# A change to a kernel

A Trainium2 kernel in raw Bass. Each change is traced through the code before it is run; then its result is given, and at the end why.

## The inputs

From the reference program:

~~~python
D_MODEL = 1024
BATCH = 1
SEQ = 256
DEPTH = 2
HEAD_DIM = 64
N_HEADS = D_MODEL // HEAD_DIM
N_HEADS_A = N_HEADS // 4
N_HEADS_B = N_HEADS // 4
N_HEADS_C = N_HEADS - N_HEADS_A - N_HEADS_B
WIDTH_A = N_HEADS_A * HEAD_DIM
WIDTH_B = N_HEADS_B * HEAD_DIM
WIDTH_C = N_HEADS_C * HEAD_DIM
DIFF_DIM = HEAD_DIM // 2
ROPE_THETA = 500000.0
ROPE_FRACTION = 4
Q_BLOCK = 128
MOBA_BLOCK = 256
MOBA_TOPK = 3
MOBA_Q_CHUNK = 32
DILATED_PATTERNS = ((128, 1), (512, 4), (2048, 16))
SW_BLOCK = 128
D_FF = ((8 * D_MODEL // 3 + 255) // 256) * 256
CONV_WIDTH = 3
EPS = 1e-6
NEG_INF = -1e30
DEPTH_2 = 1
SSM_WIDTH = D_MODEL // 2
SSM_GROUP = 16
SSM_GROUPS = SSM_WIDTH // SSM_GROUP
SSM_STATE = 64
DT_MIN = 1e-3
DT_MAX = 1e-1
ATTN_HEADS = 8
ATTN_KV_HEADS = 2
ATTN_WIDTH = ATTN_HEADS * HEAD_DIM
IDX_HEADS = 8
IDX_DIM = 32
TOPK_MAX = 256
ROPE_THETA_2 = 10000.0
NEG_BIG = -1e30
PEER_HEADS = 8
PEER_KEYS = 128
PEER_EXPERTS = PEER_KEYS * PEER_KEYS
PEER_KEY_DIM = 128
PEER_TOPK = 16
def setup_inputs(seed=0):
    out = dict(first_inputs(seed))
    for name, value in second_inputs(seed + 1).items():
        if name != "x":
            out[name + "_2"] = value
    return out
def setup_inputs(seed=0):
    import zlib
    import numpy as np
    out = dict(_drawn_inputs(seed))
    spreads = {}
    factors = {'a_re_2': 200.0,
     'norm_f_g_2': 22.961,
     'a_im_2': 32.4,
     'log_dt_2': 34.992,
     'b_re_2': 35.432,
     'b_im_2': 35.992,
     'c_re_2': 38.952,
     'c_im_2': 38.976}
    for name, (base, spread) in spreads.items():
        noise = np.random.default_rng([zlib.crc32(name.encode()), seed]).standard_normal(out[name].shape)
        drawn = base * np.exp(spread * noise) if base else spread * noise
        out[name] = __import__('jax').numpy.asarray(drawn.astype(out[name].dtype))
    for name, factor in factors.items():
        out[name] = (out[name] * factor).astype(out[name].dtype)
    return out
~~~

## The kernel

This version passes the check below. Parts that the changes do not touch are left out, as marked.

~~~python
import math
from contextlib import ExitStack
import numpy as np
import concourse.bass as bass
from concourse import mybir
F32 = mybir.dt.float32
F32R = mybir.dt.float32r
I32 = mybir.dt.int32
U32 = mybir.dt.uint32
BF16 = mybir.dt.bfloat16
ALU = mybir.AluOpType
ACTF = mybir.ActivationFunctionType
# ... lines 13 to 25 left out
K_ID, K_IOTA, K_MC, K_MD, K_CA, K_SA, K_CI, K_SI, K_INV, K_T = 0, 128, 256, 768, 1280, 1344, 1408, 1440, 1472, 1484
# ... lines 27 to 40 left out
        for ev in events:
            self.values[ev] = self.n
        return self.sem
class Engine:
    def __init__(self, e, counting):
        self.e, self.counting, self.met = e, counting, {}
    def wait_ge(self, signal, *events):
        if not events:
            value = signal.n
        elif self.counting:
            value = 0
        else:
            value = max(signal.values[ev] for ev in events)
        if value > self.met.get(signal.name, 0):
            self.met[signal.name] = value
            self.e.wait_ge(signal.sem, value)
# ... lines 57 to 68 left out
def program(nc, x_d, pos_d, consts_d, smalls_d, win_d, wout_d, wup_d, wdown_d, rows_d, wu_d, wqkv_d, wqk_d, wga_d, wsm_d,
            wglu_d, wsu_d, wau_d, wout2_d, wpq_d, keys_d, ut_d, vt_d, out_d, spill_d):
    with ExitStack() as ctx:
# ... lines 72 to 84 left out
        con_s = scoped(early, "con", K_W - 128)
        sml_s = scoped(early, "sml", S_W)
        tab_s = scoped(early, "tab", 8192)
# ... lines 88 to 103 left out
        gates = scoped(sc_2, "gates", 4096)[:, :].rearrange("p (t n) -> p t n", t=2)
        proj = scoped(sc_2, "proj", 2128)[:, :].rearrange("p (t n) -> p t n", t=2)
# ... lines 106 to 123 left out
        pe_out, act_out, dve_out, pool_out = [signal(n) for n in ("pe_out", "act_out", "dve_out", "pool_out")]
# ... lines 125 to 128 left out
        signals = [pe_out, act_out, dve_out, pool_out, act_hi, dve_lo, pool_lo, x0_in, x1_in, pos_in, id_in, con_in, sml_in, wsb_in, wsc_in,
# ... lines 130 to 165 left out
        held, halves_of, before, halved = [], [], {}, {}
# ... lines 167 to 182 left out
        for i in range(n_units):
            if i < 6:
                lower.append("pd"[i % 2])
            elif first["ut"] <= i < first["ut"] + J_GATE:
                lower.append("p")
            elif first["ut"] <= i < first["vt"]:
                lower.append("d")
            elif i in (first["win", 1] + 1, first["win", 1] + 3):
                lower.append("d")
            elif any(u <= i < u + 4 for u in normed):
                lower.append("p")
            elif i >= first["ut"]:
                lower.append("dp"[i % 2])
            elif i >= first["wpq"]:
                lower.append("dp"[i % 2])
            elif i >= first["wglu"]:
                lower.append("p")
            else:
# ... lines 201 to 203 left out
                elif first["wdown", L] <= i < first["wdown", L] + 6:
                    lower.append("p")
                elif first["wdown", L] + 6 <= i < first["wdown", L] + NTILE:
# ... lines 207 to 229 left out
        cosT = tab_s[:, 0:4096].rearrange("p (n t) -> p n t", n=16)
        sinT = tab_s[:, 4096:8192].rearrange("p (n t) -> p n t", n=16)
        tab_half = [tab_s[:, :].rearrange("p (a n t) -> p a n t", a=2, n=16)[:, :, 8 * i:8 * i + 8, :] for i in range(2)]
# ... lines 233 to 237 left out
        def con(c, n):
            return con_s[:, c - 128:c - 128 + n]
# ... lines 240 to 243 left out
        iota = con(K_IOTA, 128)
        maskC = con(K_MC, 512).rearrange("p (t k) -> p t k", t=2)
        maskD = con(K_MD, 512).rearrange("p (t k) -> p t k", t=2)
# ... lines 247 to 272 left out
        qk_cols = [768 * g + 128 * j for g in range(4) for j in range(4)]
        view = [qkv[:, :, 768 * g:768 * g + 512].rearrange("p t (u d) -> p t u d", d=32 if g == DIFF else 64) for g in range(4)]
        out_bank = {DIFF: (4, 7), DIL0: (4, 4), DIL1: (7, 7), CAUSAL: (4, 4)}
        maps1 = []
        for t in range(2):
            for u in range(8):
                o = 32 * (u % 4)
                maps1.append((t + 1, qkT[o:o + 32, u // 4, tcols(t)], qkT[o:o + 32, 2 + u // 4, 0:128 * t + 128],
                              [qkv[:, k, 512 + 64 * (u // 2):576 + 64 * (u // 2)] for k in range(2)],
                              maskC[:, t, 0:128 * t + 128], 32 ** -0.5, out_bank[DIFF][t], 64 * u, DIFF))
        for g in (DIL0, DIL1, CAUSAL):
            if g == CAUSAL:
                maps1 += [None] * NB
            for t in range(2):
                for h in range(4):
                    o = 64 * (h % 2)
                    maps1.append((t + 1, qkT[o:o + 64, 4 * g + h // 2, tcols(t)], qkT[o:o + 64, 4 * g + 2 + h // 2, 0:128 * t + 128],
                                  [qkv[:, k, 768 * g + 512 + 64 * h:768 * g + 576 + 64 * h] for k in range(2)],
                                  (maskC if g == CAUSAL else maskD)[:, t, 0:128 * t + 128], 0.125, out_bank[g][t], 256 * t + 64 * h, g))
        N_ATT = len(maps1)
        OPENING, L_EXPS = (0, 8, 10, 12, 13), (9, 11)
        STATES = (9, 10, 11)
        def held_by(maps, i):
            while i >= NB:
                i -= NB
                if maps[i]:
                    return i
            return None
        def score_bank(i):
            return i % 2 if i < 32 else 3 * (i % 2)
        def turn_bank(c):
            return 2 + c // 2 % 2 if c < 32 else 2
        def pair_of(maps, c):
            return [i for i in (c, c + 1) if 0 <= i < len(maps) and maps[i]]
        def turned_pair(maps, buf, c):
            n = 128 * maps[c][0]
            return [a.rearrange("p (i k) -> p i k", i=2)[:, :, 0:n] for a in
                    (buf[:, 2048 + 256 * (c % NB):2560 + 256 * (c % NB)], banks[turn_bank(c)][:, :])]
        att2 = tab_s[:, 0:3072]
        kk_s, ki_s = tab_s[:, 4096:4608], tab_s[:, 4608:4864]
        rel = [sel_s[:, 0:1024].rearrange("p (h s) -> p h s", h=8), tab_s[:, 0:2048].rearrange("p (h s) -> p h s", h=8)]
        sc = [sel_s[:, 1024 + 256 * t:1280 + 256 * t] for t in range(2)]
        mask2 = [sel_s[:, 1536 + 256 * t:1792 + 256 * t] for t in range(2)]
        ya = tab_s[:, 3072:4096].rearrange("p (t n) -> p t n", t=2)
        ropeQ_tmp = [gates[:, 0, 1024:1664], gates[:, 1, 1024:1664], tab_s[:, 0:640], tab_s[:, 4096:4736]]
        ropeI_tmp = [gates[:, 0, 1664:1952], gates[:, 1, 1664:1952], tab_s[:, 640:928], tab_s[:, 4736:5024]]
        N_ROPE, N_REL = 2, 7
        Q_TURNS = {(3, 1): (8, 6), (3, 2): (0, 2), (4, 0): (4, )}
        idx_of = [(t, h) for t in range(2) for h in range(4)]
        IDX = {(4, 0): 0, (4, 1): 2, (5, 0): 4, (5, 1): 6}
        CHOICE = {8: 2, 9: 4, 10: 3, 11: 3, 12: 3, 13: 3, 14: 3, 15: 3}
        C_GATES, C_GLU, C_WSU, C_WAU = (0, 2), 4, (6, 8, 12, 14), 16
        gt2 = ssb[:, 0:1024].rearrange("p (c t) -> p c t", c=4)
        Bb = [ssb[:, 512 * j:512 * j + 512].rearrange("p (n c) -> p n c", n=16) for j in range(2)]
        Br = [ssb[:, 1024 + 512 * j:1536 + 512 * j].rearrange("p (n c) -> p n c", n=16) for j in range(2)]
        tmpb = ssb[:, 2048:2560].rearrange("p (n c) -> p n c", n=16)
        Cr, nCi = cw[:, 0:512], cw[:, 512:1024]
        nCr = gy[:, 2:4, :].rearrange("p i t -> p (i t)")
        prod, *turned_z = [a.rearrange("p (a b t) -> p a b t", a=2, b=2) for a in (ssb[:, 0:1024], ssb[:, 1024:2048], ssv[:, 512:1536])]
        w_in, z = [a.rearrange("p (a t) -> p a t", a=2) for a in (ssb[:, 2048:2560], ssv[:, 0:512])]
        dsk = sml(S_DSK, 4)
        kk2 = kk_s.rearrange("p (t h r d) -> p t h r d", t=2, h=2, r=2)
        ki4 = ki_s.rearrange("p (t r d) -> p t r d", t=2, r=4)
        srcs2 = [proj[:, :, 128 * j:128 * j + 128] for j in range(4)]
        srcs2 += [kk_s.rearrange("p (t c) -> p t c", t=2)[:, :, 128 * j:128 * j + 128] for j in range(2)]
        srcs2 += [proj[:, :, 768 + 128 * j:896 + 128 * j] for j in range(2)]
        srcs2 += [ki_s.rearrange("p (t c) -> p t c", t=2)]
        maps2 = []
        for t in range(2):
            for h in range(8):
                o = 64 * (h % 2)
                maps2.append((t + 1, qT2[o:o + 64, h // 2, tcols(t)], qT2[o:o + 64, 4 + h // 4, 0:128 * t + 128],
                              [proj[:, k, 640 + 64 * (h // 4):704 + 64 * (h // 4)] for k in range(2)],
                              mask2[t][:, 0:128 * t + 128], 0.125, 4 + t, 64 * h, t))
        H = H_s[:, :].rearrange("p (j t) -> p j t", j=128)
        R_AT = 16800
        assert R_AT >= K_W - 128 + S_W + 8192 + 6144
        r_at = [R_AT]
        def RT(n):
            r_at[0] += n
            assert r_at[0] <= 32768
            return H_s[:, r_at[0] - n:r_at[0]]
        pqT = RT(4096).rearrange("p (n t) -> p n t", n=16)
        S = RT(4096).rearrange("p (t n c) -> p t n c", t=2, n=16)
        v16 = RT(256).rearrange("p (n k) -> p n k", n=16)
        i16 = RT(256).bitcast(U32).rearrange("p (n k) -> p n k", n=16)
        if16 = RT(256).rearrange("p (n k) -> p n k", n=16)
        tops = RT(128).rearrange("p (h k) -> p h k", h=8)
        pos = RT(128).bitcast(U32).rearrange("p (h k) -> p h k", h=8)
        pa, pb = RT(128), RT(128)
        pau, pbu = RT(128).bitcast(U32), RT(128).bitcast(U32)
        gt = RT(128).rearrange("p (h k) -> p h k", h=8)
# ... lines 365 to 396 left out
        def sp(q):
            q.e.dma_start(x[:, 1, :], x_d[:, 1, :]).then_inc(x1_in.up("x"), 16)
            for i in range(n_units):
# ... lines 400 to 402 left out
                elif j is not None:
# ... lines 404 to 410 left out
        def pe(p):
# ... lines 412 to 458 left out
            def by_tokens(tag, units, n_slabs, cw, nu, kper, off, ready, empties, of=range(8), skew=(), between=None, at=(0, 1), whole=hTw):
                for n in range(n_slabs):
# ... lines 461 to 464 left out
                    for h, t in order:
# ... lines 466 to 485 left out
                        elif t:
# ... lines 487 to 557 left out
            for L in range(DEPTH):
# ... lines 559 to 566 left out
                def qk_turned(js, of=(0, 1)):
                    for j in js:
                        b = rot(of)
                        claim(b)
                        p.wait_ge(pool_out if j // 4 else dve_out, ("rope", L, j // 4))
# ... lines 572 to 596 left out
                def out_unit(j, halves, between=()):
                    n, h = WOUT[j]
                    i = first["wout", L] + j
                    for t in halves:
# ... lines 601 to 611 left out
                        elif t:
# ... lines 613 to 663 left out
                for f, t in down_order:
# ... lines 665 to 667 left out
                    for n in range(2):
# ... lines 669 to 671 left out
                        p.wait_ge(pool_out, ("y", L, f))
# ... lines 673 to 678 left out
                        elif t and n:
# ... lines 680 to 700 left out
                p.wait_ge(dve_out, "Br")
                for i in range(4):
                    m = p.e.transpose(banks[b][:, i * 128:(i + 1) * 128], Br[j][:, 4 * i:4 * i + 4, :].rearrange("p n c -> p (n c)"), ids[:, :])
                m.then_inc(pe_out.up(("BT", j)), 1)
                bank_of["BT", j] = b
                emptied[b] = (act_out if j else dve_out, ("BT", j))
            low, side = [0, 1, 2, 3], (2, 3)
            def gates_projected():
                low[:] = [0, 1]
                yield from by_tokens("wga", of_kind["g"], 3, 512, 4, 2, 0, ready_whole(("n", 2)), lambda n, t: (act_out, ("ev", "wga", n, t)), of=low)
                yield from by_tokens("wga3", of_kind["g"][12:], 1, 512, 4, 2, 0, ready_whole(("n", 2)), lambda n, t: (act_out, ("ev", "wga", 3, t)), of=(5, 6))
            fill = {"q": by_tokens("wqkv", of_kind["q"], 2, 512, 4, 2, 0, ready_whole(("n", 2)), lambda n, t: (act_out, ("ev", "wqkv", n, t)), of=low),
                    "k": by_tokens("wqk", of_kind["k"], 1, 40, 1, 8, 0, ready_whole(("n", 2)), lambda n, t: (act_out, ("ev", "wqk", n, t)), of=low),
                    "g": gates_projected()}
            def state_in(m):
                pair = (2 * m, 2 * m + 1)
                for n in pair:
                    claim(4 + n % 2)
                p.wait_ge(dve_out, ("BT", 0))
                p.wait_ge(act_out, ("BT", 1), ("ev", "u", m // 2))
                for j in range(2):
                    for n in pair:
                        b, o = 4 + n % 2, 32 * (n % 4)
                        s = mm(banks[b][:, 256 * j:256 * j + 256], [(BT[o:o + 32, j, n // 4, :], uT[o:o + 32, n // 4, :])])
                        if j == 1:
                            s.then_inc(pe_out.up(("bu", n)), 1)
                            bank_of["bu", n] = b
                            emptied[b] = (dve_out, ("prod", n))
            def state_out(m):
                pair = (2 * m, 2 * m + 1)
                yb = 6 + m // 2 % 2
                if m % 2 == 0:
                    claim(yb)
                p.wait_ge(dve_out, "nCi")
                p.wait_ge(pool_out, ("prod", 2 * m + 1))
                for j, (l, a, b) in enumerate(((Cr, 0, 0), (nCr, 1, 1), (nCi, 0, 1), (nCi, 1, 0))):
                    for n in pair:
                        o = 32 * (n % 4)
                        s = p.e.matmul(banks[yb][o:o + 32, 0:256], l[:, 32 * n:32 * n + 32], turned_z[n % 2][:, a, b, :], start=j == 0, stop=j == 3, tile_position=(0, o))
                        if j == 3:
                            s.then_inc(pe_out.up(("ys", n)), 1)
                bank_of["ys", m // 2] = yb
                emptied[yb] = (dve_out, ("gy", m // 2))
# ... lines 744 to 752 stand in the diff
                        m = p.e.transpose(banks[b][:, s * 256 + t * 128:s * 256 + t * 128 + 128], srcs2[j + s][:, t, :], ids[:, :])
                m.then_inc(pe_out.up(("qT2", j)), 1)
                bank_of["qT2", j] = b
                emptied[b] = (act_out, ("qT2", j))
            def index_scores(i):
                pair = (i, i + 1)
                at = [rot(side), rot(side)]
                for b in at:
                    claim(b)
                p.wait_ge(act_out, ("qT2", 6), ("qT2", 8))
                for s in range(2):
                    for i, b in zip(pair, at):
                        t, h = idx_of[i]
                        nk, o = 128 * t + 128, 32 * h
                        m = mm(banks[b][:, nk * s:nk * s + nk], [(qT2[o:o + 32, 6 + s, tcols(t)], qT2[o:o + 32, 8, 0:nk])])
                        if s:
                            m.then_inc(pe_out.up(("idx", i)), 1)
                            bank_of["idx", i] = b
                            emptied[b] = (act_out, ("rel", i))
            state_in(0)
            for m in range(8):
                for f, kind in enumerate(FILL[m]):
                    if kind == "u":
                        input_unit((m + 1) // 2, low if m < 2 else side)
                    else:
                        next(fill[kind])
                    for j in Q_TURNS.get((m, f), ()):
                        queries_turned(j)
                    if (m, f) in IDX:
                        index_scores(IDX[m, f])
                if m < 7:
                    state_in(m + 1)
                    state_out(m)
            next(fill["g"])
            next(fill["g"])
            state_out(7)
            def glu(n):
                i, b = first["wglu"] + n, 7 - n
                unit(i)
                claim(b)
                p.wait_ge(act_out, "gelu")
                for c in range(2):
                    m = mm(banks[b][:, 256 * c:256 * c + 256], [(unit_whole(i, k, 4, tcols(c)), gy[:, k, :]) for k in range(4)])
# ... lines 796 to 798 left out
            def attention_up(t, n):
                b = 2 * t + n
                for h in range(2):
# ... lines 802 to 813 left out
                    elif t:
# ... lines 815 to 825 left out
            def me_turned(t):
                turned("me", gates, 8, (t, ), lambda t, q: (dve_out, ("me", 1, t)))
# ... lines 828 to 853 left out
            for t, n in ((0, 26), (1, 7)):
                turned(("f", 2), gates[:, :, 1024:2048], 8, (t, ), lambda t, q: (dve_out, ("nrm", ("f", 2), t, q)), of=[b for b in range(8) if b != spare])
# ... lines 856 to 896 left out
            def down(js):
                for t in range(2):
                    for j in js:
# ... lines 900 to 903 left out
                        for n in range(2):
# ... lines 905 to 911 left out
                            elif n and j == 127:
# ... lines 913 to 931 left out
        def act(a):
# ... lines 933 to 937 left out
            def stream_up_to(last):
                while at[0] <= last:
                    u = at[0]
                    at[0] += 1
                    if plan[u][2]:
# ... lines 943 to 945 left out
                        a.e.activation(high_of(u), raw_of(u), ACTF.Copy).then_inc(act_hi.up(("hi", u)), 1)
            def do(out, src, f, ev, **kw):
                a.e.activation(out, src, f, **kw).then_inc(act_out.up(ev), 1)
# ... lines 949 to 965 left out
            def turned(st, ts, nq):
                for t in ts:
                    for k, n in parts(st, 0, nq):
                        a.wait_ge(pe_out, ("T", st, t, k))
                        do(hTh[:, k:k + n, tcols(t)], quad(ps("T", st, t, k), n), ACTF.Copy, ("hTh", st, t, k))
# ... lines 971 to 977 left out
            def weights_copied(tag, maps, buf, c):
                if pair_of(maps, c) and c // 2 % 2:
                    a.wait_ge(pe_out, ("eT", tag, c))
                    do(*turned_pair(maps, buf, c), ACTF.Copy, ("eTc", tag, c))
# ... lines 982 to 987 left out
            load(con_s[:, :], consts_d[:, 128:K_W], con_in, "con")
# ... lines 989 to 993 left out
            for L in range(DEPTH):
                def qk_turned(js):
                    for j in js:
                        if j // 2 % 2:
                            a.wait_ge(pe_out, ("qkT", L, j))
                            do(qkT[:, j:j + 2, :], ps("qkT", L, j)[:, :].rearrange("p (s t) -> p s t", s=2), ACTF.Copy, ("qkT", L, j))
                def out_turned(g):
                    a.wait_ge(pe_out, ("mT", L, g))
                    do(hTh[:, 2 * g:2 * g + 2, :], ps("mT", L, g)[:, :].rearrange("p (k t) -> p k t", k=2), ACTF.Copy, ("mTh", L, g))
# ... lines 1003 to 1006 left out
                for k in range(24):
                    if k == 0 and L:
                        turned(("n", 1), (1,), 2)
                    if k % 4 == 3:
                        a.wait_ge(pe_out, ("mm", ("win", L), k // 4, 1))
                        do(qkv[:, 1, k // 4 * 512:k // 4 * 512 + 512], ps(("win", L), k // 4, 1), ACTF.Copy, ("ev", "win", L, k // 4, 1))
# ... lines 1013 to 1062 left out
                def y_high(f):
                    a.wait_ge(pool_out, ("ym", L, f))
                    do(yTh[:, f, :], cb[f % 4][0], ACTF.Copy, ("yh", L, f))
# ... lines 1066 to 1069 left out
                for f in range(NTILE):
                    stream(first["wup", L] + 2 * f)
                    stream(first["wup", L] + 2 * f + 1)
                    if f >= 4:
                        a.wait_ge(pool_out, ("y", L, f - 4))
# ... lines 1075 to 1084 left out
                for f, t in down_order:
# ... lines 1086 to 1089 left out
                    elif f == NTILE - 1:
# ... lines 1091 to 1101 left out
            a.e.dma_start(cw, wsm_d[:, 1024:2048]).then_inc(wsc_in.up("wsc"), 16)
            for t in range(2):
                a.wait_ge(pe_out, ("T", ("n", 2), t, 0))
                do(hTw[:, 0:4, tcols(t)], quad(ps("T", ("n", 2), t, 0)), ACTF.Copy, ("hT", ("n", 2), t, 0))
            def input_unit(c):
                a.wait_ge(pe_out, ("mm", "u", c))
                do(uT[:, c, :], ps("u", c)[:, 0:256], ACTF.Copy, ("ev", "u", c))
            input_unit(0)
            a.wait_ge(pe_out, ("BT", 1))
            do(BT[:, 1], quad(ps("BT", 1)), ACTF.Copy, ("BT", 1))
            a.wait_ge(dve_out, ("phase", 1))
            do(tab_half[1], tab_half[1], ACTF.Sin, ("tab", 1), scale=SIN_SCALE)
            def queries():
                for n in range(2):
                    for h in range(4):
                        if h == 3:
                            for t in range(2):
                                a.wait_ge(pe_out, ("mm", "wqkv", n, t))
                                do(proj[:, t, n * 512:(n + 1) * 512], ps("wqkv", n, t), ACTF.Copy, ("ev", "wqkv", n, t))
                        yield
            def index_queries():
                for t in range(2):
                    a.wait_ge(pe_out, ("mm", "wqk", 0, t))
                    do(proj[:, t, 1024:1064], ps("wqk", 0, t)[:, 0:40], ACTF.Copy, ("ev", "wqk", 0, t))
                yield
            def gates_projected():
                for n in range(4):
                    for h in range(4):
                        if h == 3:
                            for t in range(2):
                                tag = ("wga", n, t) if n < 3 else ("wga3", 0, t)
                                a.wait_ge(pe_out, ("mm", *tag))
                                do(gates[:, t, n * 512:(n + 1) * 512], ps(*tag), ACTF.Sigmoid if n < 3 else ACTF.Copy, ("ev", "wga", n, t))
                        yield
            def queries_turned(j):
                ns = min(2, 9 - j)
                a.wait_ge(pe_out, ("qT2", j))
                do(qT2[:, j:j + ns, :], ps("qT2", j)[:, 0:256 * ns].rearrange("p (s t) -> p s t", s=ns), ACTF.Copy, ("qT2", j))
            def index_scores(i):
                t, h = idx_of[i]
                a.wait_ge(pe_out, ("idx", i))
                a.wait_ge(pool_out, ("prod", N_REL))
                do(rel[t][:, h:8:4, :], ps("idx", i)[:, 0:256 * t + 256].rearrange("p (s k) -> p s k", s=2), ACTF.Relu, ("rel", i))
# ... lines 1145 to 1158 stand in the diff
                    next(fill[FILL[m][f]])
                for j in Q_TURNS.get((m, f), ()):
                    queries_turned(j)
                if (m, f) in IDX:
                    index_scores(IDX[m, f])
                    index_scores(IDX[m, f] + 1)
            a.wait_ge(dve_out, ("gy", 3))
            do(gy, gy, ACTF.Gelu_apprx_tanh, "gelu")
            def ya_turned(t):
                a.wait_ge(pe_out, ("T", "ya", t))
                do(hTw[:, 0:4, tcols(t)], quad(banks[4 + t]), ACTF.Copy, ("hT", "ya", t))
            for c in range(0, 20, 2):
                if c == C_GLU:
                    for _ in fill["g"]:
                        pass
                for i in pair_of(maps2, c):
                    exps("d", maps2, att2, i)
                weights_copied("d", maps2, att2, c - 2)
                if c == C_GLU:
                    for t in range(2):
                        a.wait_ge(act_out, ("ev", "wga", 3, t))
                        do(gates[:, t, 1536:2048], gates[:, t, 1536:2048], ACTF.Sigmoid, ("gate", t))
                    for n in range(2):
                        a.wait_ge(pe_out, ("glu", n))
                        do(banks[7 - n][:, :], banks[7 - n][:, :], ACTF.Sigmoid, ("glu", n))
                if c >= 10:
                    stream(first["wsu"] + (c - 10) // 2)
                if c == C_WAU - 2:
                    ya_turned(0)
            ya_turned(1)
            turned("me", (0, ), 2)
            for i in range(1, 4):
                if i == 3:
                    turned("me", (1, ), 2)
                stream(first["wau"] + i)
            for h in range(4):
                stream(first["wout2"] + h)
            stream_to_norm(("f", 2), first["wout2"] + 4, first["row", "f", 2], gates[:, :, 1024:2048], ("xa", 2))
            a.wait_ge(dve_out, ("nrm", ("f", 2), 1, 1))
            a.e.dma_start(spill_d, xs[:, :]).then_inc(spilled.up("spill"), 16)
            for c in range(16):
                if c % 2:
                    a.wait_ge(pe_out, ("mm", "pq", c))
                    do(pqT[:, c, :], ps("pq", c)[:, 0:256], ACTF.Copy, ("ev", "pq", c))
                stream(first["wpq"] + c)
            for t in range(2):
                for n in (4, 12):
                    a.wait_ge(pe_out, ("S", t, n))
                    do(S[:, t, n:n + 4, :], quad(ps("S", t, n)), ACTF.Copy, ("S", t, n))
            stream(first["keys"])
            stream(first["keys"] + 1)
            for j in range(128):
# ... lines 1211 to 1224 left out
                if 0 <= g < N_GR:
                    a.wait_ge(pe_out, ("G", g))
                    do(H[:, j + 1:128, 4 * g:4 * g + 4], banks[gate_bank(g)][:, :].rearrange("p (t j) -> p j t", t=4)[:, j + 1:128, :],
                       ACTF.Copy, ("Gs", g))
            def split_gated(j):
# ... lines 1230 to 1232 left out
                do(ach[j % 2], H[:, j, :], ACTF.Copy, ("ach", j))
# ... lines 1234 to 1251 left out
            a.wait_ge(pool_out, ("rs", "o", 1))
# ... lines 1253 to 1255 left out
        def dve(v):
# ... lines 1257 to 1295 left out
            def scale(st, t, buf, row):
                v.wait_ge(pool_out, ("rs", st, t))
# ... lines 1298 to 1321 left out
            def opening():
                v.wait_ge(pos_in, "pos")
                v.wait_ge(con_in, "con")
                copy(posf, pos_i)
                a3 = ang.rearrange("p (t f) -> p t f", t=2)
                tt(a3, posf.unsqueeze(2).broadcast_to([128, 2, 12]), con(K_INV, 12).unsqueeze(1).broadcast_to([128, 2, 12]), ALU.mult)
# ... lines 1328 to 1391 left out
            def phase_tables(L):
                tv, ptmp = con(K_T, 256), headtmp.rearrange("p (n t) -> p n t", n=2)
# ... lines 1394 to 1404 left out
            def rope(u, half, cos, sin, tmp, ev):
                n = 2 * u.shape[2] * half
                per = tmp[0].shape[1] // n
                ts4 = [tmp[i // per][:, i % per * n:(i % per + 1) * n].rearrange("p (t u f) -> p t u f", t=2, u=u.shape[2]) for i in range(4)]
                x1, x2 = u[:, :, :, 0:half], u[:, :, :, half:2 * half]
                cb_ = cos.unsqueeze(2).broadcast_to([128, 2, u.shape[2], half])
                sb_ = sin.unsqueeze(2).broadcast_to([128, 2, u.shape[2], half])
                tt(ts4[0], x1, cb_, ALU.mult)
                tt(ts4[1], x2, sb_, ALU.mult, alone=True)
                tt(ts4[2], x2, cb_, ALU.mult, alone=True)
                tt(ts4[3], x1, sb_, ALU.mult, alone=True)
                tt(x1, ts4[0], ts4[1], ALU.subtract)
                tt(x2, ts4[2], ts4[3], ALU.add, ev)
# ... lines 1418 to 1459 left out
            for L in range(DEPTH):
                spare = [mix[:, t, c:c + 128] for t in range(2) for c in (768, 896)]
                def difference(t):
# ... lines 1463 to 1469 left out
                    tt(ta, oA[:, :, 0, :], r[:, 0:8:2].unsqueeze(2).broadcast_to([128, 4, 64]), ALU.mult)
                    tt(tb, oA[:, :, 1, :], rl.unsqueeze(2).broadcast_to([128, 4, 64]), ALU.mult, ("mix", L, DIFF, t, "ps"))
# ... lines 1472 to 1478 left out
                    tt(ta, ta, gd[L].unsqueeze(1).broadcast_to([128, 4, 64]), ALU.mult)
                    v.wait_ge(pool_out, ("rs", DIFF, L, t))
                    tt(mix[:, t, 0:256].rearrange("p (h d) -> p h d", h=4), ta, rl.unsqueeze(2).broadcast_to([128, 4, 64]), ALU.mult, ("mix", L, DIFF))
                def normalised(g, last):
# ... lines 1483 to 1486 left out
                    for t in range(2):
                        tt(mix[:, t, 256 * g:256 * g + 256].rearrange("p (h d) -> p h d", h=4),
                           banks[out_bank[g][t]][:, 256 * t:256 * t + 256].rearrange("p (h d) -> p h d", h=4),
                           r[:, 4 * t:4 * t + 4].unsqueeze(2).broadcast_to([128, 4, 64]), ALU.mult, ("mix", L, g))
# ... lines 1491 to 1513 left out
                for k in range(24):
# ... lines 1515 to 1518 left out
                    elif k == 0 or k % 4 == 3 and k > 3:
# ... lines 1520 to 1527 left out
                    if k == 3:
                        v.wait_ge(act_out, "cosP", ("ev", "win", L, 0, 1))
                        rope(view[DIFF], 4, cosp[:, :, 0:4], sinp[:, :, 0:4], spare, ("rope", L, DIFF))
# ... lines 1531 to 1576 left out
                for f, t in down_order:
# ... lines 1578 to 1581 left out
                    if f == NTILE - 1:
# ... lines 1583 to 1585 left out
                        if L:
# ... lines 1587 to 1592 left out
                            v.wait_ge(pool_out, ("rs", "g", t))
# ... lines 1594 to 1596 left out
                            v.wait_ge(pool_out, ("rs", ("n", 2), t))
# ... lines 1598 to 1614 left out
            krb = kr.unsqueeze(2).broadcast_to([128, 16, 32])
            kib = ki.unsqueeze(2).broadcast_to([128, 16, 32])
# ... lines 1617 to 1632 left out
            def chosen():
                for t in range(2):
                    s_, m_ = sc[t][:, 0:128 * t + 128], mask2[t][:, 0:128 * t + 128]
                    for h in range(8):
                        r, wcol = rel[t][:, h, :], proj[:, t, 1056 + h:1057 + h]
# ... lines 1638 to 1640 left out
                        else:
                            stt(s_, r, wcol, s_, ALU.mult, ALU.add)
                        if h % 2:
                            yield
                    stt(s_, s_, 0.0625, maskC[:, t, 0:128 * t + 128], ALU.mult, ALU.add)
                    for r in range(8):
                        v.wait_ge(dve_out)
                        v.e.max(m8, s_).then_inc(dve_out.up(), 1)
                        v.wait_ge(dve_out)
                        v.e.match_replace(s_, m8, s_, TAKEN).then_inc(dve_out.up(), 1)
                        yield
                    ts(m_, s_, -2e38, NEG, ALU.is_gt, ALU.mult)
                    tt(m_, m_, maskC[:, t, 0:128 * t + 128], ALU.add, ("sel", t))
            choice = chosen()
            def product(n):
                cs = tab_s[:, :].rearrange("p (a n t) -> p a n t", a=2, n=16)[:, :, n, :]
                csb = cs.unsqueeze(1).broadcast_to([128, 2, 2, 256])
                bv = ps("bu", n)[:, :].rearrange("p (a t) -> p a t", a=2)
                v.wait_ge(pe_out, ("bu", n))
                v.wait_ge(act_out, ("tab", n // 8))
                tt(prod, bv.unsqueeze(2).broadcast_to([128, 2, 2, 256]), csb, ALU.mult, ("prod", n))
            def products_summed(n):
                v.wait_ge(dve_out)
                tt(w_in[:, 0, :], prod[:, 0, 0, :], prod[:, 1, 1, :], ALU.add, ("w", n, 0), alone=True)
                tt(w_in[:, 1, :], prod[:, 1, 0, :], prod[:, 0, 1, :], ALU.subtract, ("w", n, 1), alone=True)
            def scanned(n):
                if n:
                    v.wait_ge(pool_out, ("prod", n - 1))
                for j in range(2):
                    v.wait_ge(dve_out, ("w", n, j))
                    v.e.tensor_tensor_scan(z[:, j, :], rr[:, n:n + 1].broadcast_to([128, 256]), w_in[:, j, :], 0.0, ALU.mult, ALU.add
                                           ).then_inc(dve_out.up(("z", n)), 1)
            product(0)
            for n in range(16):
                products_summed(n)
                scanned(n)
                if n < 15:
                    product(n + 1)
                if n < 2:
                    ts(x[:, n, :], mix[:, n, :], rstg[:, n:n + 1], None, ALU.mult, None)
                if n % 4 == 1 and n > 1:
                    skipped(n - 2)
                if n == 2 * N_ROPE + 1:
# ... lines 1684 to 1690 stand in the diff
            def gated_slab(tag, which, n, t):
                sl = gates[:, t, which * 1024 + n * 512:which * 1024 + (n + 1) * 512]
                v.wait_ge(pe_out, ("mm", tag, n, t))
                tt(sl, ps(tag, n, t)[:, :], sl, ALU.mult, ("ga" if which else "gs", n, t))
                if which:
                    s0 = gates[:, t, n * 512:(n + 1) * 512]
                    tt(s0, s0, sl, ALU.add, ("me", n, t))
            v.wait_ge(act_out, "gelu")
            for c in range(0, 20, 2):
                if c == 8:
                    for _ in choice:
                        pass
                for i in pair_of(maps2, c):
                    masked("d", maps2, att2, i)
                weights_copied("d", maps2, att2, c - 2)
                if c < 8:
                    next(choice, None)
                if c == C_GLU + 2:
                    for n in range(2):
                        v.wait_ge(act_out, ("glu", n))
                        tt(gt2[:, 2 * n:2 * n + 2, :], gy[:, 2 * n:2 * n + 2, :], banks[7 - n][:, :].rearrange("p (c t) -> p c t", c=2), ALU.mult, ("glu", n))
                if c in (C_WSU[1] + 2, C_WSU[3] + 2):
                    for t in range(2):
                        gated_slab("wsu", 0, (c - C_WSU[1]) // 6, t)
                if c in (10, 18):
                    t = c // 18
                    r = rden[:, 8 * t:8 * t + 8]
                    v.wait_ge(act_out, ("ex", "d", 8 * t + 7))
                    reciprocal(r, den[:, 8 * t:8 * t + 8])
                    v.wait_ge(pe_out, ("pv", "d", 8 * t + 7))
                    tt(ya[:, t, :].rearrange("p (h d) -> p h d", h=8), banks[4 + t][:, :].rearrange("p (h d) -> p h d", h=8),
                       r.unsqueeze(2).broadcast_to([128, 8, 64]), ALU.mult, ("ya", t))
                if c == C_WAU:
                    gated_slab("wau", 1, 0, 0)
            gated_slab("wau", 1, 1, 0)
            gated_slab("wau", 1, 0, 1)
            turned("me", (0, ), 2)
            gated_slab("wau", 1, 1, 1)
            turned("me", (1, ), 2)
            to_norm(("f", 2), "wout2", first["wout2"], first["row", "f", 2], gates[:, :, 1024:2048], ("xa", 2))
            for c in range(16):
                if c % 2 == 0:
                    v.wait_ge(pe_out, ("mm", "pq", c))
# ... lines 1734 to 1738 left out
                    copy(S[:, t, n:n + 4, :], quad(ps("S", t, n)), ("S", t, n), alone=True)
# ... lines 1740 to 1752 left out
            def routing(t):
# ... lines 1754 to 1758 left out
                tt(cand.rearrange("p h (i j) -> p h i j", i=16), vv[:, :, 0, :].unsqueeze(3).broadcast_to([128, 8, 16, 16]),
                   vv[:, :, 1, :].unsqueeze(2).broadcast_to([128, 8, 16, 16]), ALU.add)
# ... lines 1761 to 1765 left out
                tt(gt, tops, tops[:, :, 0:1].broadcast_to([128, 8, 16]), ALU.subtract, ("top", t))
# ... lines 1767 to 1774 left out
                for c, pp in ((0, pa), (1, pb)):
                    tt(oh, pp.rearrange("p (h k) -> p h k", h=8).unsqueeze(3).broadcast_to([128, 8, 16, 16]),
                       iot.unsqueeze(1).unsqueeze(1).broadcast_to([128, 8, 16, 16]), ALU.is_equal)
                    yield
                    tt(oh, oh, ifv[:, :, c, :].unsqueeze(2).broadcast_to([128, 8, 16, 16]), ALU.mult)
# ... lines 1780 to 1784 left out
                tt(gt, gt, zs.unsqueeze(2).broadcast_to([128, 8, 16]), ALU.mult, ("picked", t))
# ... lines 1786 to 1854 left out
            v.wait_ge(pool_out, ("rs", "o", 0))
            ts(xg[:, 0, :], xg[:, 0, :], rstd[:, 0:1], None, ALU.mult, None, ("fin", 0))
            v.wait_ge(pool_out, ("rs", "o", 1))
            ts(xg[:, 1, out_half[0]], xg[:, 1, out_half[0]], rstd[:, 1:2], None, ALU.mult, None, ("fin", 1))
        def pool(g):
# ... lines 1860 to 1867 left out
            def tt(out, a, b, op, ev=None, alone=False):
                if not alone:
                    g.wait_ge(pool_out)
                g.e.tensor_tensor(out, a, b, op).then_inc(pool_out.up(ev), 1)
# ... lines 1872 to 1884 left out
            def rope(u, half, cos, sin, tmp, ev):
                n = 2 * u.shape[2] * half
                per = tmp[0].shape[1] // n
                ts4 = [tmp[i // per][:, i % per * n:(i % per + 1) * n].rearrange("p (t u f) -> p t u f", t=2, u=u.shape[2]) for i in range(4)]
                x1, x2 = u[:, :, :, 0:half], u[:, :, :, half:2 * half]
                cb_ = cos.unsqueeze(2).broadcast_to([128, 2, u.shape[2], half])
                sb_ = sin.unsqueeze(2).broadcast_to([128, 2, u.shape[2], half])
                tt(ts4[0], x1, cb_, ALU.mult)
                tt(ts4[1], x2, sb_, ALU.mult)
                tt(ts4[2], x2, cb_, ALU.mult)
                tt(ts4[3], x1, sb_, ALU.mult)
                tt(x1, ts4[0], ts4[1], ALU.subtract)
                tt(x2, ts4[2], ts4[3], ALU.add, ev)
            g.e.memset(neghalf, -0.5).then_inc(pool_out.up("neghalf"), 1)
# ... lines 1899 to 1902 left out
            for L in range(DEPTH):
# ... lines 1904 to 1909 left out
                for k in range(24):
                    if k < 23:
                        stream(first["win", L] + k)
                    if k in ROPES and ROPES[k] != DIFF:
                        g.wait_ge(dve_out, ("ev", "win", L, k // 4, 0), ("rope", L, DIFF))
                        g.wait_ge(act_out, "cosP", ("ev", "win", L, k // 4, 1))
                        rope(view[ROPES[k]], 8, cosp[:, :, 4:12], sinp[:, :, 4:12], spare, ("rope", L, ROPES[k]))
# ... lines 1917 to 1920 left out
                for j in range(6):
                    stream(first["wout", L] + j)
                for t in range(2):
                    root(("f", L), t)
                    g.wait_ge(dve_out, ("nrm", ("f", L), t, 1))
                stream(first["wout", L] + 6)
                stream(first["wout", L] + 7)
                stream(first["row", "f", L])
                def y_low(f):
                    g.wait_ge(act_out, ("yh", L, f))
                    tt(yTl[:, f, :], cb[f % 4][0], yTh[:, f, :].bitcast(F32), ALU.subtract, ("y", L, f))
                for f in range(NTILE):
                    stream(first["wup", L] + 2 * f)
                    stream(first["wup", L] + 2 * f + 1)
                    g.wait_ge(act_out, ("silu", L, f))
                    g.wait_ge(dve_out, ("conv", L, f, 1))
                    tt(cb[f % 4][0], cb[f % 4][2], cb[f % 4][1], ALU.mult, ("ym", L, f))
                    if f:
                        y_low(f - 1)
                y_low(NTILE - 1)
                for f, t in down_order:
                    if f == NTILE - 1:
                        if L:
                            root("g", t)
                            root(("n", 2), t)
                            g.wait_ge(dve_out, ("nrm", ("n", 2), t))
                        else:
                            root(("n", 1), t)
                            g.wait_ge(dve_out, ("nrm", ("n", 1), t, 1))
                    if t:
                        stream(first["wdown", L] + f)
                stream(first["row", "n", 1] if L == 0 else first["row", "g"])
            stream(first["row", "n", 2])
            for n in range(16):
                cs = tab_s[:, :].rearrange("p (a n t) -> p a n t", a=2, n=16)[:, :, n, :]
                csb = cs.unsqueeze(1).broadcast_to([128, 2, 2, 256])
                g.wait_ge(dve_out, ("z", n))
                g.wait_ge(act_out, ("tab", n // 8))
                if n >= 2:
                    g.wait_ge(pe_out, ("ys", n - 2))
                tt(turned_z[n % 2], z.unsqueeze(2).broadcast_to([128, 2, 2, 256]), csb, ALU.mult, ("prod", n))
                if n == 2 * N_ROPE + 1:
                    cosI = con(K_CI, 32).rearrange("p (t f) -> p t f", t=2)
# ... lines 1964 to 1969 stand in the diff
                stream(first["wsu"] + i)
            for i in range(4):
                stream(first["wau"] + i)
            for h in range(4):
                stream(first["wout2"] + h)
            stream_to_norm(("f", 2), first["wout2"] + 4, first["row", "f", 2])
            for c in range(16):
                stream(first["wpq"] + c)
            stream(first["keys"])
            stream(first["keys"] + 1)
            for j in range(128):
                stream(first["ut"] + j)
            for j in range(126):
                stream(first["vt"] + j)
            stream(first["vt"] + 126)
            stream(first["vt"] + 127)
            for t in range(2):
                root("o", t)
        for engine in (pe, sp, act, dve, pool):
            engine(Engine(Count(), True))
        for s in signals:
            s.n = 0
        block = ctx.enter_context(nc.Block())
        @block.sync
        def _(e):
            sp(Engine(e, False))
        @block.scalar
        def _(e):
            act(Engine(e, False))
        @block.vector
        def _(e):
            dve(Engine(e, False))
        @block.tensor
        def _(e):
            pe(Engine(e, False))
        @block.gpsimd
        def _(e):
            pool(Engine(e, False))
def constants():
    c = np.zeros((128, K_W), np.float32)
    c[:, K_ID:K_ID + 128] = np.eye(128, dtype=np.float32)
    c[:, K_IOTA:K_IOTA + 128] = np.arange(128)
    p = np.arange(128)
    k = np.arange(256)
    for t in range(2):
# ... lines 2015 to 2020 left out
        for dim, kc, ks in ((64, K_CA, K_SA), (32, K_CI, K_SI)):
# ... lines 2022 to 2036 left out
def layout(i):
# ... lines 2038 to 2063 left out
    a["rows"] = np.stack([np.broadcast_to(np.asarray(g), (128, 1024)) for g in (
# ... lines 2065 to 2067 left out
    a["wqkv"] = slabs(w2[:, 512:1536], 512)
# ... lines 2069 to 2092 left out
_ORDER = ["x", "pos", "consts", "smalls", "win", "wout", "wup", "wdown", "rows", "wu", "wqkv", "wqk", "wga", "wsm", "wglu", "wsu",
# ... lines 2094 to 2109 left out
~~~

## The check

Each version is built for the chip and then run in the instruction-level simulator with its race detector on. The run must end, and the outputs must be finite and agree with the reference within bounds. A version can fail by a data race, a semaphore race, a deadlock, NaN or inf, wrong values, a read of memory that it has not written, or a refusal by the build. The simulator fills memory that was never written with NaN and refuses most reads of bytes that still belong to an earlier tile.

## Change 1, to the kernel above

~~~diff
--- before.py
+++ after.py
@@ -744,9 +744,14 @@
             def queries_turned(j):
                 b = rot(side)
                 claim(b)
-                p.wait_ge(act_out, "dup")
-                p.wait_ge(dve_out, "ropeQ")
-                p.wait_ge(pool_out, "ropeI")
+                if j < 4:
+                    p.wait_ge(dve_out, "ropeQ")
+                elif j == 4:
+                    p.wait_ge(act_out, "dupK")
+                elif j == 6:
+                    p.wait_ge(pool_out, "ropeI")
+                else:
+                    p.wait_ge(act_out, "dupI")
                 ns = min(2, 9 - j)
                 for s in range(ns):
                     for t in range(2):
@@ -1145,14 +1150,14 @@
             fill = {"q": queries(), "k": index_queries(), "g": gates_projected()}
             for m, f in [(m, f) for m in range(8) for f in range(len(FILL[m]))]:
                 if (m, f) == (N_ROPE + 1, 1):
-                    a.wait_ge(dve_out, "ropeQ")
                     a.wait_ge(pool_out, "ropeI")
                     for t in range(2):
-                        do(ki4[:, t], proj[:, t, 1024:1056].unsqueeze(1).broadcast_to([128, 4, 32]), ACTF.Copy, None)
+                        do(ki4[:, t], proj[:, t, 1024:1056].unsqueeze(1).broadcast_to([128, 4, 32]), ACTF.Copy, "dupI")
+                    a.wait_ge(pool_out, "ropeK")
                     for t in range(2):
                         kv = proj[:, t, 512:640].rearrange("p (h d) -> p h d", h=2)
                         for r in range(2):
-                            do(kk2[:, t, :, r, :], kv, ACTF.Copy, "dup")
+                            do(kk2[:, t, :, r, :], kv, ACTF.Copy, "dupK")
                 if FILL[m][f] == "u":
                     input_unit((m + 1) // 2)
                 else:
@@ -1684,7 +1689,7 @@
                     cosA = con(K_CA, 64).rearrange("p (t f) -> p t f", t=2)
                     sinA = con(K_SA, 64).rearrange("p (t f) -> p t f", t=2)
                     v.wait_ge(act_out, ("ev", "wqkv", 1, 1))
-                    rope(proj[:, :, 0:640].rearrange("p t (u d) -> p t u d", d=64), 32, cosA, sinA, ropeQ_tmp, "ropeQ")
+                    rope(proj[:, :, 0:512].rearrange("p t (u d) -> p t u d", d=64), 32, cosA, sinA, [w[:, 0:512] for w in ropeQ_tmp], "ropeQ")
                 for _ in range(CHOICE.get(n, 0)):
                     next(choice)
             skipped(15)
@@ -1964,6 +1969,10 @@
                     sinI = con(K_SI, 32).rearrange("p (t f) -> p t f", t=2)
                     g.wait_ge(act_out, ("ev", "wqk", 0, 1))
                     rope(proj[:, :, 768:1056].rearrange("p t (u d) -> p t u d", d=32), 16, cosI, sinI, ropeI_tmp, "ropeI")
+                    cosA = con(K_CA, 64).rearrange("p (t f) -> p t f", t=2)
+                    sinA = con(K_SA, 64).rearrange("p (t f) -> p t f", t=2)
+                    g.wait_ge(act_out, ("ev", "wqkv", 1, 1))
+                    rope(proj[:, :, 512:640].rearrange("p t (u d) -> p t u d", d=64), 32, cosA, sinA, [w[:, 512:640] for w in ropeQ_tmp], "ropeK")
             for i in range(2):
                 stream(first["wglu"] + i)
             for i in range(4):
~~~

### Trace

**Step 1. The hunks.**
- PE `queries_turned(j)`: the three waits "dup", "ropeQ", "ropeI" become one wait chosen by `j`.
- ACT at `(m, f) == (N_ROPE + 1, 1)`, that is (3, 1): the wait on "ropeQ" goes. The `ki4` copies now come after "ropeI" and carry "dupI". The `kk2` copies come after a new wait on "ropeK" and carry "dupK".
- DVE at n == 5: the query rope shrinks from `proj[:, :, 0:640]` to 0:512, with each temporary cut to `w[:, 0:512]`.
- Pool at n == 5: after "ropeI", a new rope on `proj[:, :, 512:640]` with temporaries `w[:, 512:640]`, event "ropeK".

**Step 2. PE waits, by the calls that occur.** `Q_TURNS` gives j = 8, 6 at (3, 1), j = 0, 2 at (3, 2), j = 4 at (4, 0).
- j = 8 reads `srcs2[8]`, which is `ki_s`; the `else` branch waits on "dupI".
- j = 6 reads `proj` 768:1024, roped by Pool; it waits on "ropeI".
- j = 0 and 2 read `proj` 0:512; they wait on "ropeQ".
- j = 4 reads `srcs2[4]` and `srcs2[5]`, both `kk_s`; it waits on "dupK".

Each event is raised several times for the dups, and `self.values[ev] = self.n` keeps the last count, so "dupI" means both copies and "dupK" all four. Each name matches its source's last intended writer.

**Step 3. Shapes of the two ropes.** DVE: `u` has 512/64 = 8 units, half = 32, so n = 2·8·32 = 512; the temporaries are 512 wide, per = 1, and four separate buffers come out. Pool: 2 units, n = 2·2·32 = 128; temporaries are 128 wide, per = 1. All operands are fp32 SBUF, and Pool already issues `tensor_tensor` with the same access form in "ropeI". No legality fault shows.

**Step 4. Does the new Pool rope get its inputs?** It waits `("ev", "wqkv", 1, 1)` on ACT, the second token tile of slab n = 1, which holds columns 512:1024. ACT evicts t = 0 before t = 1, and the event counts cover both. `cosA` and `sinA` lie in `con_s`, loaded long before. Pool's own chain is kept by `g.wait_ge(pool_out)` before each `tt`. This closes.

**Step 5. Can the new waits hang?** ACT at (3, 1) waits on "ropeK"; Pool reaches it after `("z", 5)`, "ropeI" and the `wqkv` eviction. The old code made ACT wait there on "ropeQ", which needed the same eviction, so that eviction must already precede (3, 1) in ACT's order. Pool's path through n = 5 needs `("z", 5)` and `("ys", 3)`. `("ys", 3)` comes from `state_out(1)`, which PE issues before fill 2. No cycle appears.

**Step 6. The bytes of the temporaries.** `ropeQ_tmp` is `gates[:, 0, 1024:1664]`, `gates[:, 1, 1024:1664]`, `tab_s[:, 0:640]`, `tab_s[:, 4096:4736]`. Split:
- DVE takes gates 1024:1536 twice, tab 0:512 and tab 4096:4608.
- Pool takes gates 1536:1664 twice, tab 512:640 and tab 4608:4736.

`ropeI_tmp` uses tab 640:928 and 4736:5024. The three sets are disjoint, so DVE and Pool do not meet. Against the rotation tables: tab 512:640 and 4608:4736 are table n = 2, and Pool is past n = 5 by then, with DVE's product 2 long complete before `("z", 5)`. This also closes.

**Step 7. The temporaries against the duplicated keys.** `kk_s, ki_s = tab_s[:, 4096:4608], tab_s[:, 4608:4864]`. So Pool's fourth temporary, tab 4608:4736, is the first half of `ki_s`, and it is exactly `ki4[:, 0]` (128 columns for t = 0). DVE's fourth temporary, tab 4096:4608, is exactly `kk_s`.

Is ACT's write of `ki4[:, 0]` ordered with Pool's ropeK? ACT's lines are `a.wait_ge(pool_out, "ropeI")`, then the two `ki4` copies with "dupI", and only afterwards `a.wait_ge(pool_out, "ropeK")`. Pool goes on after "ropeI" into `rope(proj[:, :, 512:640]...)`. Its fourth `tt`, `tt(ts4[3], x1, sb_, ALU.mult)`, writes tab 4608:4736, and its sixth, `tt(x2, ts4[2], ts4[3], ALU.add, ev)`, reads it. The only cross-engine wait Pool makes between is `("ev", "wqkv", 1, 1)`, an ACT event issued earlier than the dups, which says nothing of them. The Trainium skill's architecture page says the engines run in parallel and synchronize only through semaphores. So nothing orders ACT's copy with Pool's write and read of those bytes, in either direction. This is a race on 128 columns across 128 partitions.

The outcomes also differ in value: a copy landing first is overwritten by `x1·sin` in `ki_s`; one landing between the fourth and sixth `tt` spoils the rotated key.

**Step 8. The removed "ropeQ" wait.** ACT writes all of `kk_s`, tab 4096:4608, after "ropeK" alone. DVE's ropeQ writes those bytes by its fourth `tt` and reads them by its last. Is there another path from DVE's rope to ACT?
- Pool's ropeK does not wait on "ropeQ". Pool's last DVE wait is `("z", 5)`, and DVE issues ropeQ after `scanned(5)`.
- Before fill 3, PE passes `state_in(3)`, which claims banks freed by `("prod", 4)` and `("prod", 5)`, and `state_out(2)`, which waits Pool's `("prod", 5)`. All of these precede ropeQ.
- ACT's own `index_scores` wait on `("prod", 7)` comes only from (4, 0) onwards.

On the printed lines, a second unordered pair exists here: ACT's `kk2` copies against DVE's temporary. Timing may favour DVE finishing first, but no semaphore says so. PE's wait on "ropeQ" for j = 0 comes after, at (3, 2), and does not bind ACT.

**Step 9. Remaining places.** ACT's later evictions into `gates` 1024:2048 against the rope temporaries: once ACT has passed `("prod", 7)`, Pool is past ropeK, and DVE is past ropeQ through `("z", 7)`. `FILL` is left out, so whether the first such eviction follows (4, 0) is not settled here. The values in `proj` 640:768 are not rotated in either version. No PSUM bank changes hands in the diff.

**Step 10. Weighing.** Step 7 holds on every schedule as an absence of ordering: ACT is released at the very event after which Pool starts to use the same bytes as scratch. Step 8 is a second pair of the same class. Wrong values could follow, but the race detector should stop at the unordered access first. No hang or build refusal is indicated. The forecast is a data race on `tab_s[:, 4608:4736]` between ACT's "dupI" copy and Pool's ropeK temporary, with `tab_s[:, 4096:4608]` as the second candidate.

Verdict before the run: it fails with a data race (chance of passing: 3 in 100).

### Result

The version failed with a data race.

~~~text
RaceCondition: Single-core race (core 0)
WRITE(tab) without proper synchronization with prior op READ(tab) which is Pool instruction #236, but this WRITE is only synchronized with Pool instructions through #230.
Prior Instruction I-19775 :  PL TensorTensor wait:S[pool_out]>=158 out=[dt.float32@proj_set+544:[[2128, 128], [1064, 2], [64, 2], [1, 32]]] in=[dt.float32@tab_set+512:[[8192, 128], [1, 128]], dt.float32@tab_set+4608:[[8192, 128], [1, 128]]] op=AluOpType.add  update:S[pool_out]++1
Current Instruction I-2303 : ACT Activation wait:S[pool_out]>=153 out=[dt.float32@tab_set+4608:[[8192, 128], [1, 128]]] in=[dt.float32@proj_set+1024:[[2128, 128], [0, 4], [1, 32]], 0, 1, 0] func=ActivationFunctionType.Copy  update:S[act_out]++1
~~~

## Trying a fix

Step 7: ACT's `ki4[:, 0]` WRITE at tab+4608 waits for pool_out 153, while Pool #236 still READs tab+4608; ACT is synchronized through #230. Step 8 is likewise open. Supply ropeK scratch outside `ki_s`, keeping early "dupI", and "ropeQ" before `kk2`.

~~~diff
--- before.py
+++ after.py
@@ -1155,4 +1155,5 @@
                         do(ki4[:, t], proj[:, t, 1024:1056].unsqueeze(1).broadcast_to([128, 4, 32]), ACTF.Copy, "dupI")
                     a.wait_ge(pool_out, "ropeK")
+                    a.wait_ge(dve_out, "ropeQ")
                     for t in range(2):
                         kv = proj[:, t, 512:640].rearrange("p (h d) -> p h d", h=2)
@@ -1973,5 +1974,5 @@
                     sinA = con(K_SA, 64).rearrange("p (t f) -> p t f", t=2)
                     g.wait_ge(act_out, ("ev", "wqkv", 1, 1))
-                    rope(proj[:, :, 512:640].rearrange("p t (u d) -> p t u d", d=64), 32, cosA, sinA, [w[:, 512:640] for w in ropeQ_tmp], "ropeK")
+                    rope(proj[:, :, 512:640].rearrange("p t (u d) -> p t u d", d=64), 32, cosA, sinA, [w[:, 160:288] for w in ropeI_tmp], "ropeK")
             for i in range(2):
                 stream(first["wglu"] + i)
~~~

The last 128 columns of `ropeI_tmp` lie at tab 800:928, tab 4896:5024 and gates 1824:1952, clear of `ki_s`, which ends at 4864. Pool's own waits order their reuse after ropeI. The restored "ropeQ" wait orders `kk2` after DVE's scratch use, and the version before the change had it at the same place. Left-out lines of `FILL` remain a small risk, as does a fault hidden behind the first; passing is likely. Chance of passing: 90 in 100.

The patched version passed the check.

The pass confirms that scratch outside `ki_s` ends the reported race; the restored "ropeQ" wait was not tested alone, and the patched version was not run on a chip. The patch cures the fault and keeps the split ropes and the early "dupI"; it gives up only that the `kk2` copies, and ACT's work behind them, did not wait for "ropeQ" there. In the forecast, "at the same place" is wrong: that wait stood before the `ki4` copies, and now stands after them.

## Why change 1 failed

The rule is in the message: a write must be ordered after another engine's earlier reads of its bytes, by its own wait or through other waits, and the wait on "ropeI" covers nothing of ropeK. In the earlier kernel the same copy waited for "ropeQ" as well as "ropeI", and DVE's rope was the user of that scratch.

A chip would be exposed too: the Trainium skill's architecture page has engines synchronize only through semaphores, so `ki_s` or the rotated key could be corrupted. Not run on a chip.

The trace in hindsight. Step 7 decided it, and the message confirms the columns, the two engines and the missing order; of the two accesses in Pool's rope it names the read.

Step 8 goes too far in one detail: the printed lines do not order Pool's `("prod", 5)` before ropeQ, since DVE waits for it only in `scanned(6)`. They show that it does not wait for ropeQ, which is all that the step needs.

Step 8's second pair, ACT's `kk2` copies against DVE's temporary 4096:4608, was not reported, since the run stopped at the first. It is likely real on the printed lines. The patched version does not have it, because `a.wait_ge(dve_out, "ropeQ")` now stands before those copies; the version without that line alone was not run. Step 9 left the gates evictions open because `FILL` is left out; the passing run raises no objection there, but its ACT waits on "ropeQ" again at (3, 1), so it does not settle the point for the failing version.

To carry over. When work is split across engines and its scratch is sliced, compare each slice's columns with every buffer aliased onto them, and check that a later writer is ordered, directly or through other waits, after the last use by the engine that now uses that slice.
